# A change to a kernel

A Trainium2 kernel in raw Bass for eight cores. Each change is traced through the code before it is run; then its result is given, and at the end why.

## The inputs

From the reference program:

~~~python
D_MODEL = 1024
BATCH = 8
SEQ = 2048
DEPTH = 1
DEC_BATCH = 16
DEC_SEQ = 2048
HEAD_DIM = 64
N_HEADS_A = 8
N_HEADS_B = 8
WIDTH_A = N_HEADS_A * HEAD_DIM
WIDTH_B = N_HEADS_B * HEAD_DIM
DILATED_PATTERNS = ((128, 1), (512, 4), (2048, 16))
ROPE_THETA = 500000.0
ROPE_DIM = HEAD_DIM // 4
GRID_W = 64
NA_ROWS_MAX = 8
NA_COLS = 16
NA_COL_BLOCK = NA_COLS
NA_COL_SPAN = 2 * NA_COLS
RPB_ROWS = 2 * NA_ROWS_MAX - 1
RPB_COLS = 2 * NA_COLS - 1
D_FF = 2816
CONV_W = 3
EPS = 1e-6
NEG_INF = -1e30
IN_SPLITS = (WIDTH_A, 2 * WIDTH_A, 3 * WIDTH_A, 3 * WIDTH_A + WIDTH_B,
             3 * WIDTH_A + 2 * WIDTH_B, 3 * WIDTH_A + 3 * WIDTH_B, 3 * WIDTH_A + 3 * WIDTH_B + D_MODEL)
IN_COLS = 3 * WIDTH_A + 3 * WIDTH_B + 2 * D_MODEL
def setup_inputs(seed: int = 0) -> dict:
    key = jax.random.key(seed)
    ks = jax.random.split(key, 20)
    D, L = D_MODEL, DEPTH
    def nrm(k, shape, scale):
        return jax.random.normal(k, shape, jnp.float32) * scale
    return {
        "x_prompt": nrm(ks[0], (BATCH, SEQ, D), 1.0),
        "x_sample": nrm(ks[1], (DEC_BATCH, DEC_SEQ, D), 1.0),
        "c_prompt": nrm(ks[2], (BATCH, D), 1.0),
        "c_sample": nrm(ks[3], (DEC_BATCH, D), 1.0),
        "w_ada": nrm(ks[4], (L, D, 6 * D), 0.5 * D ** -0.5),
        "b_ada": nrm(ks[5], (L, 6 * D), 0.02),
        "g_mix_pre": 1.0 + nrm(ks[6], (L, D), 0.05),
        "g_mix_post": 1.0 + nrm(ks[7], (L, D), 0.05),
        "g_ffn_pre": 1.0 + nrm(ks[8], (L, D), 0.05),
        "g_ffn_post": 1.0 + nrm(ks[9], (L, D), 0.05),
        "w_in": nrm(ks[10], (L, D, IN_COLS), D ** -0.5),
        "rpb": nrm(ks[11], (L, N_HEADS_B, RPB_ROWS, RPB_COLS), 0.1),
        "w_branch_a": nrm(ks[12], (L, WIDTH_A, D), WIDTH_A ** -0.5),
        "w_branch_b": nrm(ks[13], (L, WIDTH_B, D), WIDTH_B ** -0.5),
        "w_out": nrm(ks[14], (L, D, D), D ** -0.5),
        "w_up": nrm(ks[15], (L, D, 2 * D_FF), D ** -0.5),
        "conv_w": nrm(ks[16], (L, CONV_W, 2 * D_FF), CONV_W ** -0.5),
        "conv_b": nrm(ks[17], (L, 2 * D_FF), 0.02),
        "w_down": nrm(ks[18], (L, D_FF, D), D_FF ** -0.5),
    }
~~~

## The kernel

This version passes the check below. Parts that the changes do not touch are left out, as marked.

~~~python
import contextlib
import numpy as np
import concourse.bass as bass
import concourse.mybir as mybir
from concourse.bass_utils import run_bass_kernel_spmd
F32 = mybir.dt.float32
BF16 = mybir.dt.bfloat16
AF = mybir.ActivationFunctionType
ALU = mybir.AluOpType
S = 2048
D = 1024
NSEQ = 3
NEG = -240000.0
EPS = 1e-6
RES = tuple(4 * (p % 4) + p // 4 for p in range(16))
def _rope_tables():
    half = 8
# ... lines 18 to 37 left out
def _b_tables():
    at, rows, cols, ok, n = {}, [], [], [], 0
    rk, ck = np.repeat(np.arange(8), 16), np.tile(np.arange(16), 8)
    for cb in (0, 1, 3):
        for kb in (0, 1, 3):
            (c0, c1), (r0, r1) = B_COLS[cb], B_ROWS[kb]
            qc = np.repeat(np.arange(c0, c1), r1 - r0)
            qr = np.tile(np.arange(r0, r1), c1 - c0)
            kc, kr = 16 * cb + ck, 8 * kb + rk
            cs, rs = np.clip(qc - 8, 0, 48), np.clip(qr - 4, 0, 24)
            v = (kc[:, None] >= cs) & (kc[:, None] < cs + 16) & (kr[:, None] >= rs) & (kr[:, None] < rs + 8)
            rows.append(np.clip(kr[:, None] - qr + 7, 0, 14))
            cols.append(np.clip(kc[:, None] - qc + 15, 0, 30))
            ok.append(v)
            at[B_KIND[cb], B_KIND[kb]] = n
            n += len(qc)
# ... lines 54 to 60 stand in the diff
    return np.ascontiguousarray(v.reshape(nch, 128).T)
class Fills:
    def __init__(self):
        self.count = [0] * 8
        self.told = [0] * 8
        self.at = {}
    def put(self, key, bank, tells=True, frees=True):
        self.at[key] = (bank, self.count[bank])
# ... lines 69 to 107 left out
GROUPS = (b_groups(), a_groups())
NG = (len(GROUPS[0]), len(GROUPS[1]))
PAIR_COLS = [[sum(unit[4] for unit in groups[n]) for n in range(0, len(groups), 2)] for groups in GROUPS]
assert all(sum(unit[4] for unit in groups[n + 1]) == cols for groups, pairs in zip(GROUPS, PAIR_COLS) for n, cols in zip(range(0, len(groups), 2), pairs))
DONE = [[max(i for i, g in enumerate(groups) if any(piece[0] == b for unit in g for piece in unit[6])) + 1 for b in range(4)] for groups in GROUPS]
FIRST = [min(i for i, g in enumerate(GROUPS[1]) if g[0][0] == order) for order in range(3)]
# ... lines 114 to 124 stand in the diff
    return s * 8 * (NG[0] + NG[1]) + mixer * 8 * NG[0] + n
def mod_fills(s, place):
    ch = MOD_PLACES.get(place) if s == 0 else None
    return [] if ch is None else [("modT", ch - 1)] * (ch > 4) + [("mod", ch)] * (ch < 12)
def plan():
    F = Fills()
    for ch in range(4):
        F.put(("mod", ch), 2 * ch)
        F.put(("modT", ch), 2 * ch + 1)
    for q in range(16):
        F.put(("ln", 0, 0, q), q % 8)
    for s in range(NSEQ):
        for mixer in range(2):
# ... lines 138 to 142 left out
            def mod(place):
# ... lines 144 to 175 left out
        for tcn in range(5):
# ... lines 177 to 203 left out
def build():
# ... lines 205 to 209 left out
    consts_d = dram("consts", [128, NCC])
    sp_d = dram("sp", [128, NSP])
    G_d = dram("G", [8, 128, NTB])
    wada_d = dram("w_ada", [12, 128, 4096])
    wqkv_d = dram("w_qkv", [2, 128, 12288])
# ... lines 215 to 221 left out
    tab_d = dram("tab", [8, 128, NTB], "Internal", BF16)
    rden_d = dram("rden_rows", [2, S], "Internal")
    cs_d = dram("cos_sin_rows", [128, 2 * S], "Internal", BF16)
    v_d = dram("v_rows", [2, S, 768], "Internal", BF16)
    A = nc.alloc_sbuf_tensor
    identb = A("identb", [128, 128], BF16)
    identf = A("identf", [128, 128], F32)
    band = A("band", [128, 640], BF16)
# ... lines 230 to 236 left out
    def at(name, off, shape, dt):
        return nc.alloc_sbuf_tensor_at(name, shape, dt, offset=ARENA + off)
# ... lines 239 to 247 left out
    wv = [at("w_v_b", 32768, [128, 4096], BF16), at("w_v_a", 139264, [128, 4096], BF16)]
    wqk = at("w_qk", 147456, [128, 8192], BF16)
    v1 = [at("v_near%d" % i, 139264 + 6144 * i, [128, 16 * 192], BF16) for i in range(2)]
    v4 = [at("v_mid%d" % i, 151552 + 6144 * i, [128, 16 * 192], BF16) for i in range(2)]
    sums = [at("sums%d" % i, off, [128, S], F32) for i, off in enumerate((163840, 172032, 57344))]
    rdenb = at("rden", 180224, [128, S], F32)
    num, den = sums[0:2], rdenb
    tabs = [at("table%d" % i, off, [128, NTB], BF16) for i, off in enumerate((188416, 194560, 49152))]
    expb = [at("exp%d" % i, 200704 + 2048 * i, [128, 1024], BF16) for i in range(NEXP)]
    ra = [at("rot%d" % i, 163840 + 8192 * i, [128, S], BF16) for i in range(2)]
# ... lines 258 to 267 stand in the diff
    wout = at("w_out", 139264, [128, 8192], BF16)
    mg = [at("merged0", 90112, [128, 4096], BF16), at("merged1", 155648, [128, 4096], BF16)]
    XM_AT = (176128, 180224, 196608, 126976, 131072, 135168)
    xm = [at("x_merge%d" % i, XM_AT[i], [128, D], F32) for i in range(6)]
    g1t, a2t, b2t = [at(n, 163840 + 4096 * i, [128, D], F32) for i, n in enumerate(("g1", "a2", "b2"))]
# ... lines 273 to 290 left out
    def bankap(b, off, dims, p0=0, np_=128):
        return bass.AP(PS, p0 * 4096 + b * 512 + off, [[4096, np_]] + [list(x) for x in dims])
    def tap(t, row, off, dims, p0=0, np_=128):
        return bass.AP(t, p0 * row + off, [[row, np_]] + [list(x) for x in dims])
    F = plan()
    st = contextlib.ExitStack()
    sem = lambda name: st.enter_context(nc.semaphore(name))
    s_full = [sem("bank%d_full" % b) for b in range(8)]
    s_free = [sem("bank%d_free" % b) for b in range(8)]
    def full(key):
        return s_full[F[key][0]], F["told", key] + 1
    def freed(key):
        b, g = F[key]
        return s_free[b], g + 1
# ... lines 305 to 316 stand in the diff
    s_vst, s_vsa = [sem("v_row_stored%d" % i) for i in range(4)], [sem("v_rows_a_stored%d" % i) for i in range(4)]
    s_vb, s_va, s_kc = [sem("v_b_loaded%d" % i) for i in range(4)], [sem("v_near_loaded%d" % i) for i in range(2)], [sem("k_mid_reordered"), sem("k_near_reordered")]
    s_vm = [[sem("v_mid%d_loaded%d" % (c, i)) for c in range(4)] for i in range(2)]
    s_pv, s_att, s_atta = sem("pv_done"), sem("att_b_written"), sem("att_a_written")
    s_ln, s_rdena = sem("log_den_a"), sem("rden_a_ready")
    s_drow, s_rrow, s_rst, s_rden = sem("den_row_gathered"), sem("den_row_inverted"), sem("rden_row_stored"), [sem("rden_spread%d" % e) for e in range(2)]
    s_wab, s_gw, s_wo = sem("w_ab_loaded"), [sem("w_gate_loaded%d" % c) for c in range(8)], sem("w_out_loaded")
    s_sig, s_mul, s_mg = sem("sigmoid_ready"), sem("gated"), sem("merged_ready")
    s_esq, s_erms, s_erstd, s_en, s_y1 = sem("res_squares"), sem("res_rms"), sem("res_rstd"), sem("res_normed"), sem("y_ready")
    s_x1st, s_xf = [sem("x1_stored%d" % i) for i in range(6)], [sem("x1_loaded%d" % i) for i in range(2)]
    s_upv, s_ctr, s_right = sem("up_ready"), sem("conv_centre"), sem("conv_done")
    s_gelu, s_gT = sem("gelu_ready"), sem("gT_ready")
    s_wup, s_wdn0, s_wdn1 = [sem("w_up_loaded%d" % i) for i in range(3)], sem("w_down_loaded0"), sem("w_down_loaded1")
    s_dn, s_y = sem("down_ready"), [sem("y_stored%d" % i) for i in range(2)]
# ... lines 331 to 342 left out
        return bass.AP(x_d, (s * S + RES[q]) * D, [[16 * D, 128], [1, D]])
    def y_tile(s, q):
# ... lines 345 to 358 stand in the diff
        return xm[q % 6] if which else x0[q] if s == 0 else xn
# ... lines 360 to 371 stand in the diff
            for k in range(8):
                i = pe.matmul(bank(b, sub * 3, 3), lhsT=w[:, k * 512 + sub * 128:k * 512 + sub * 128 + 128], rhs=silub[:, k * 3:k * 3 + 3],
                              start=(k == 0), stop=(k == 7), skip_group_check=True)
        i.then_inc(s_full[b], 1)
    def pe_modT(pe, ch):
        b, g = F["modT", ch]
        pe.wait_ge(s_col, ch + 1)
        if g:
            pe.wait_ge(s_free[b], g)
        pe.transpose(out=bank(b, 0, 128, 0, 12), in_=colb[ch % 2][:], identity=identf[:]).then_inc(s_full[b], 1)
    def pe_mod_place(pe, s, place):
        for what, ch in mod_fills(s, place):
            if what == "mod":
# ... lines 385 to 387 left out
    def pe_ln(pe, s, which, q):
        n = ln_index(s, which, q)
        b, g = F["ln", s, which, q]
        pe.wait_ge(s_hb, n + 1)
        if g:
            pe.wait_ge(s_free[b], g)
        for j in range(8):
            i = pe.transpose(out=tap(PSh, 8192, b * 1024 + j * 128, [(1, 128)]), in_=hb[n % 2][:, j * 128:(j + 1) * 128], identity=identb[:])
        i.then_inc(s_full[b], 1)
    def pe_v(pe, s, mixer):
        pe.wait_ge(s_wv[mixer], 16 * (s + 1))
        for r in range(16):
# ... lines 400 to 402 left out
            if g:
                pe.wait_ge(s_free[b], g)
# ... lines 405 to 407 left out
                pe.wait_ge(s_y1, s * 16 - (0, 2, 1)[b // 2])
            for k in range(8):
# ... lines 410 to 416 stand in the diff
                if g:
                    pe.wait_ge(s_free[b], g)
                for k in range(8):
                    w = ((hp * 2 + qk) * 8 + k) * 128
                    i = pe.matmul(bank(b), lhsT=wqk[:, w:w + 128], rhs=hT[:, k * S + tcn * 512:k * S + tcn * 512 + 512],
# ... lines 422 to 425 left out
    def pe_rot(pe, s, qk):
        pe.wait_ge(s_ra[qk], (128, 64)[qk] * (s + 1))
        for c in range(4):
            b, g = F["rot", s, qk, c]
            if g:
                pe.wait_ge(s_free[b], g)
            pe.matmul(bank(b), lhsT=swapb[:], rhs=ra[qk][:, c * 512:(c + 1) * 512], start=True, stop=True).then_inc(s_full[b], 1)
    def pe_scores(pe, s, mixer, n):
        h, i = n // NG[mixer], n % NG[mixer]
        hp, e = h // 2, h % 2
        b, g = F["sc", s, mixer, n]
        pe.wait_ge(s_free[b], g)
        if mixer == 0 and i == 0:
            pe.wait_ge(*table_loaded(s, h))
        if mixer == 1 and e == 0 and i in FIRST[1:]:
            pe.wait_ge(s_kc[FIRST.index(i) == 1], s * 4 + hp + 1)
        col = 0
# ... lines 443 to 449 stand in the diff
            mm.then_inc(s_full[b], 1)
    def pe_weighted(pe, s, mixer, n, touched):
        h, i = n // NG[mixer], n % NG[mixer]
        hp, e = h // 2, h % 2
# ... lines 454 to 463 left out
        ex = expb[group_index(s, mixer, n) // 2 % NEXP]
        col = n % 2 * 512
        for order, _, block, queries, nq, mask, pieces in GROUPS[mixer][i]:
            v = (v16, v1[hp % 2], v4[hp % 2])[order] if mixer else vb
            row, v0 = (3072, block * 192) if order else (12288, block * 768 + hp * 192) if mixer else (12288, (hp * 16 + block) * 192)
            for b, p0, np_, (o0, odims) in pieces:
                first = b not in touched
                if first:
                    touched.add(b)
                    pe.wait_ge(s_free[b], F["acc", s, mixer, h, b][1])
# ... lines 474 to 476 left out
        mm.then_inc(s_pv, 1)
# ... lines 478 to 484 left out
        for hp in range(4):
# ... lines 486 to 507 left out
    def pe_wo(pe, s, q):
        tcn, tt = q // 4, q % 4
# ... lines 510 to 513 left out
        for hf in range(2):
            b, g = F["wo", s, q, hf]
            pe.wait_ge(s_free[b], g)
# ... lines 517 to 520 left out
    def pe_merge(pe, s):
        pe.wait_ge(s_wab, 16 * (s + 1))
        for tcn in range(4):
            for what, c in merge_fills(tcn):
                b, g = F[what, s, tcn, c]
                pe.wait_ge(s_free[b], g)
                if what in ("a", "b"):
                    x = int(what == "b")
                    if tcn == c == 0:
                        pe.wait_ge(*att_written(s, 1 - x, 7))
# ... lines 531 to 553 left out
    def pe_ffn(pe, s):
        for j in range(22):
            u = s * 22 + j
            pe.wait_ge(s_wup[u % 3], 16 * ((u - u % 3) // 3 + 1))
            for half in range(2):
                for c in range(2):
                    if u:
                        pe.wait_ge(s_right, 6 * (u - 1) + 3 * half + 2 * c + 1)
# ... lines 562 to 596 left out
        for ch in range(4):
# ... lines 598 to 609 left out
    def act_modT(act, ch):
        b, _ = F["modT", ch]
        act.wait_ge(*full(("modT", ch)))
        if ch >= 2:
            act.wait_ge(s_parst[ch % 2], 48 * (ch // 2))
        act.activation(out=rowb[ch % 2][:], in_=bank(b, 0, 128, 0, 12), func=AF.Identity).then_inc(s_free[b], 1)
        act.wait_ge(*freed(("modT", ch)))
        for q in range(3):
            act.dma_start(out=bass.AP(par_d, (ch // 2 * NSEQ + q) * D + ch % 2 * 512, [[128, 4], [1, 128]]),
                          in_=rowb[ch % 2][4 * q:4 * q + 4, :]).then_inc(s_parst[ch % 2], 16)
    def act_ln_square(act, s, which, q):
# ... lines 621 to 633 left out
        act.activation(out=stat[:, 4 + c:5 + c], in_=stat[:, c:c + 1], func=AF.Identity if which else AF.Sqrt, scale=1.0 / D, bias=epsb[:, 0:1]).then_inc(s_lrms, 1)
    def ln_key(n):
        return n // 32, n // 16 % 2, n % 16
    def act_ln_write(act, s, which, q):
        b, _ = F["ln", s, which, q]
        act.wait_ge(*full(("ln", s, which, q)))
        act.activation(out=tap(hT, 8 * S, q * 128, [(S, 8), (1, 128)]), in_=tap(PSh, 8192, b * 1024, [(128, 8), (1, 128)]),
                       func=AF.Identity).then_inc(s_free[b], 1)
    def act_q(act, s, mixer):
        for hp in range(4):
            for tcn in range(4):
                key = ("qk", s, mixer, hp, 0, tcn)
                b, _ = F[key]
                act.wait_ge(*full(key))
# ... lines 648 to 654 stand in the diff
    def act_v(act, s):
        act.wait_ge(s_pad, 10 * s + 10)
        for r in range(16):
            b, _ = F["v", s, 1, r]
            act.wait_ge(*full(("v", s, 1, r)))
            act.activation(out=tap(v16, 12288, r * 768, [(192, 4), (128, 2), (1, 64)]), in_=bankap(b, 0, [(128, 4), (64, 2), (1, 64)]),
                           func=AF.Identity).then_inc(s_free[b], 1)
    def act_exp(act, s, mixer, n):
        b, _ = F["sc", s, mixer, n]
        p = group_index(s, mixer, n) // 2
        act.wait_ge(*full(("sc", s, mixer, n + 1)))
# ... lines 666 to 672 stand in the diff
            for e in range(2):
                for b in (2 * k, 2 * k + 1):
                    act.wait_ge(*freed(("acc", s, 1, 2 * hp + e, b)))
            act.activation(out=half, in_=half, func=AF.Ln).then_inc(s_ln, 1)
        else:
            act.wait_ge(s_ln, 2 * (s * 4 + hp) + k - 1)
            act.activation(out=half, in_=half, func=AF.Exp, scale=-1.0).then_inc(s_rdena, 1)
# ... lines 680 to 690 stand in the diff
        for n in range(0, 8 * NG[mixer], 2):
            act_exp(act, s, mixer, n)
            if n in extra:
                act_rden(act, s, *extra[n])
# ... lines 695 to 702 stand in the diff
        c = 16 + n % 4
        if n >= 4:
# ... lines 705 to 707 left out
        act.activation(out=stat[:, 4 + c:5 + c], in_=stat[:, c:c + 1], func=func, scale=1.0 / D, bias=epsb[:, 0:1]).then_inc(s_erms, 1)
    def act_wo(act, s, q):
        for hf in range(2):
            act.wait_ge(*full(("wo", s, q, hf)))
        act_epilogue(act, s * 32 + q, bank(F["wo", s, q, 0][0], 0, 1024), AF.Identity)
    def act_merge(act, s):
        for tcn in range(4):
            for c in range(8):
# ... lines 716 to 718 left out
                for x, what in enumerate(("ga", "gb")):
                    b, _ = F[what, s, tcn, c]
                    act.wait_ge(*full((what, s, tcn, c)))
                    act.activation(out=sig[(c % 2) * 2 + x][:], in_=bank(b), func=AF.Sigmoid).then_inc(s_free[b], 1)
# ... lines 723 to 742 left out
        ch = isg * 22 + j
        return [spt[:, o + ch:o + ch + 1] for o in (SP_CW0, SP_CW1, SP_CW2, SP_CB)]
    def act_centre(act, u, half, c):
        w0, w1, w2, cb = convs(u % 22, half)
        t = tg if half else tv[u % 2]
        act.wait_ge(s_upv, 4 * u + 2 * half + c + 1)
        act.activation(out=t[:, c * 1024:(c + 1) * 1024], in_=bank(4 * half + 2 * c, 0, 1024), func=AF.Identity, scale=w1, bias=cb).then_inc(s_ctr, 1)
    def act_gelu(act, u):
        for c, (at_, dims) in enumerate(HALVES):
            act.wait_ge(s_right, 6 * u + 5 + c)
            act.activation(out=tap(tg, S, at_, dims), in_=tap(tg, S, at_, dims), func=AF.Gelu_apprx_tanh).then_inc(s_gelu, 1)
# ... lines 754 to 785 left out
        for ch in range(4):
# ... lines 787 to 805 left out
    def dve_mod(dve, ch):
        part, ch0 = ch // 2, ch * 4
        b, _ = F["mod", ch]
        c = colb[ch % 2]
        dve.wait_ge(*full(("mod", ch)))
        if ch >= 2:
            dve.wait_ge(*full(("modT", ch - 2)))
        dims = [(4, 3), (1, 4)]
        gain = {1: SP_GPRE, 2: SP_GPOST, 4: SP_FPRE, 5: SP_FPOST}.get(part)
        dve.tensor_tensor(out=tap(c, 12, 0, dims), in0=bankap(b, 0, [(1, 3), (3, 4)]), in1=tap(spt, NSP, SP_BADA + ch0, [(0, 3), (1, 4)]),
                          op=ALU.add).then_inc(s_free[b], 1)
        dve.wait_ge(*freed(("mod", ch)))
        if gain is None:
            dve.tensor_copy(out=c[:], in_=c[:]).then_inc(s_col, 1)
        else:
            dve.scalar_tensor_tensor(out=tap(c, 12, 0, dims), in0=tap(c, 12, 0, dims), scalar=1.0 if part in (1, 4) else 0.0,
                                     in1=tap(spt, NSP, gain + (ch % 2) * 4, [(0, 3), (1, 4)]), op0=ALU.add, op1=ALU.mult).then_inc(s_col, 1)
    def dve_ln(dve, s, which, q):
# ... lines 824 to 834 left out
        if n >= 2:
            dve.wait_ge(s_hb, n - 1)
            dve.wait_ge(*full(("ln",) + ln_key(n - 2)))
# ... lines 838 to 851 stand in the diff
        dve.wait_ge(*full(("v", s, 0, r)))
        if r == 0:
# ... lines 854 to 856 left out
        dve.tensor_copy(out=tap(vrow, 3072, r % 4 * 768, [(192, 4), (128, 2), (1, 64)]),
                        in_=bankap(b, 0, [(128, 4), (64, 2), (1, 64)])).then_inc(s_free[b], 1)
    def dve_k(dve, s, mixer):
        for hp in range(4):
            for tcn in range(4):
                key = ("qk", s, mixer, hp, 1, tcn)
                b, _ = F[key]
                dve.wait_ge(*full(key))
                if mixer == 0:
                    i = dve.tensor_copy(out=tap(kt[hp], S, tcn, [(512, 4), (16, 32), (4, 4)]), in_=bankap(b, 0, [(1, 4), (4, 32), (128, 4)]))
# ... lines 867 to 874 stand in the diff
        dve.wait_ge(s_ra[qk], (128, 64)[qk] * (s + 1))
        for c in range(4):
# ... lines 877 to 881 left out
            dve.tensor_tensor(out=ropt[0][:, p0:p0 + 512], in0=ra[qk][:, lo:hi], in1=csb[:, lo:hi], op=ALU.mult).then_inc(s_rp1, 1)
            dve.wait_ge(*full(("rot", s, qk, c)))
            dve.tensor_tensor(out=ropt[1][:, p0:p0 + 512], in0=bank(b), in1=csb[:, S + lo:S + hi], op=ALU.mult).then_inc(s_free[b], 1)
            dve.wait_ge(s_rp1, m + 1)
# ... lines 886 to 896 stand in the diff
        dve.reciprocal(out=den_row(h), in_=den_row(h)).then_inc(s_rrow, 1)
# ... lines 898 to 904 stand in the diff
        dve.wait_ge(s_pv, group_index(s, 1, h * NG[1] + DONE[1][b]))
        if b == 0:
            if hp:
                dve.wait_ge(*att_written(s, 1, 2 * hp - 2))
            else:
                dve.wait_ge(*att_written(s, 0, 7))
        for t, p0 in ((den, 64 - 64 * e), (num[hp % 2], 64 * e)):
            i = dve.tensor_copy(out=t[64 * e:64 * e + 64, b * 512:(b + 1) * 512], in_=bank(b, 0, 512, p0, 64))
        i.then_inc(s_free[b], 1)
    def dve_att_a(dve, s, hp):
        dve.wait_ge(s_rdena, 2 * (s * 4 + hp + 1))
        dve.tensor_tensor(out=att[1][:, hp * S:(hp + 1) * S], in0=num[hp % 2][:], in1=den[:], op=ALU.mult).then_inc(s_atta, 1)
    def dve_mixer(dve, s, mixer):
# ... lines 918 to 950 stand in the diff
        c = 16 + n % 4
        if n % 32 >= 16:
# ... lines 953 to 955 left out
        dve.scalar_tensor_tensor(out=src, in0=src, scalar=stat[:, 8 + c:9 + c], in1=gt[:], op0=ALU.mult, op1=ALU.mult).then_inc(s_en, 1)
        dve.wait_ge(s_en, n + 1)
    def dve_gated(dve, s, tcn, c):
# ... lines 959 to 961 left out
        dve.tensor_tensor(out=mg[tcn % 2][:, c * 512:(c + 1) * 512], in0=sig[o][:], in1=sig[o + 1][:], op=ALU.add).then_inc(s_mg, 1)
    def dve_merge(dve, s):
        for tcn in range(4):
# ... lines 965 to 967 left out
            for c in range(8):
# ... lines 969 to 971 left out
                if c == 0 and tcn >= 2:
                    dve.wait_ge(*full(("wo", s, (tcn - 2) * 4 + 3, 1)))
# ... lines 974 to 978 left out
    def dve_gate(dve, s, tcn, c, x):
# ... lines 980 to 982 left out
        dve.wait_ge(*full((y, s, tcn, c)))
        dve.wait_ge(*freed((g, s, tcn, c)))
        dve.tensor_tensor(out=t[:], in0=bank(b), in1=t[:], op=ALU.mult).then_inc(s_free[b], 1)
    def dve_merge_tail(dve, s, tcn, c):
        for kind, tt in MERGE_TAIL.get(c, ()):
            if kind == "wo":
# ... lines 989 to 994 left out
                for hf in range(2):
                    x1 = xm[q % 6][:, hf * 512:hf * 512 + 512]
                    dve.tensor_tensor(out=x1, in0=bank(b + hf), in1=x1, op=ALU.add).then_inc(s_free[b + hf], 1)
# ... lines 998 to 1003 left out
    def dve_taps(dve, u, half):
# ... lines 1005 to 1009 left out
        dve.wait_ge(s_ctr, 4 * u + 2 * half + 2)
# ... lines 1011 to 1014 left out
        dve.wait_ge(s_right, 6 * u + 3 * half + 1)
# ... lines 1016 to 1019 left out
    def dve_ffn(dve, s):
# ... lines 1021 to 1024 left out
        for q in range(16):
# ... lines 1026 to 1032 left out
            dve.tensor_tensor(out=xf[q % 2][:], in0=bank(2 * (q % 3), 0, 1024), in1=xf[q % 2][:], op=ALU.add).then_inc(s_y1, 1)
# ... lines 1034 to 1037 left out
        for ch in range(4):
# ... lines 1039 to 1049 left out
    def pool_times(pool, u):
        j = u % 22
        for c, (at_, dims) in enumerate(HALVES):
            pool.wait_ge(s_gelu, 2 * u + c + 1)
            pool.wait_ge(s_right, 6 * u + c + 2)
            pool.tensor_tensor(out=tap(gT, 22 * S, j * S + at_, dims), in0=tap(tg, S, at_, dims), in1=tap(tv[u % 2], S, at_, dims), op=ALU.mult).then_inc(s_gT, 1)
    def pool_att(pool, s, h):
        pool.wait_ge(s_rden[h % 2], 16 * (s * 4 + h // 2 + 1))
        pool.wait_ge(s_pad, 10 * s + 9)
        if s or h:
            pool.wait_ge(s_att, s * 8 + h)
        normalised(pool, s, h).then_inc(s_att, 1)
    def pool_mixers(pool, s):
        pool.dma_start(out=wqk[:], in_=wqkv_d.ap()[0][:, 4096:12288]).then_inc(s_wqk, 16)
        if s == 0:
            pool.wait_ge(s_hb, 16)
        pool.memset(tap(vrow, 3072, 64, [(192, 16), (1, 64)]), 1.0).then_inc(s_pad, 1)
        for hp in range(4):
            for e in range(2):
# ... lines 1069 to 1114 stand in the diff
                pool.dma_start(out=wab[:], in_=wab_d.ap()).then_inc(s_wab, 16)
        pool.wait_ge(s_pv, group_index(s, 1, 6 * NG[1]))
        for c in range(5):
            pool.dma_start(out=gw[c][:], in_=wgate_d.ap()[c]).then_inc(s_gw[c], 16)
    def pool_k_mid(pool, s, hp):
        if hp >= 2:
            pool.wait_ge(s_pv, group_index(s, 1, (2 * hp - 2) * NG[1]))
        pool.tensor_copy(out=k4[hp % 2][:], in_=tap(kt[hp], S, 0, [(512, 4), (1, 128), (128, 4)])).then_inc(s_kc[0], 1)
    def pool_k_near(pool, s, hp):
        if hp >= 1:
            pool.wait_ge(s_pv, group_index(s, 1, (2 * hp - 1) * NG[1] + FIRST[1] + 8))
        pool.tensor_copy(out=k1[:], in_=tap(kt[hp], S, 0, [(1, 128), (128, 4), (512, 4)])).then_inc(s_kc[1], 1)
# ... lines 1127 to 1137 left out
        for tcn in range(1, 4):
# ... lines 1139 to 1153 left out
    def pool_ffn(pool, s):
# ... lines 1155 to 1170 left out
        if s + 1 < NSEQ:
            pool.dma_start(out=wv[0][:], in_=wqkv_d.ap()[0][:, 0:4096]).then_inc(s_wv[0], 16)
    def pool_program(pool):
        for t, c0, n in ((identb, C_ID, 128), (band, C_BAND, 640), (swapb, C_SW, 128)):
            pool.dma_start(out=t[:], in_=consts_d.ap()[:, c0:c0 + n]).then_inc(s_cstb, 16)
        for ch in range(4):
            pool.dma_start(out=wada[ch][:], in_=wada_d.ap()[ch]).then_inc(s_ada[ch], 16)
        pool.wait_ge(*full(("mod", 0)))
        pool.wait_ge(s_ab1, 32)
        pool.dma_start(out=wv[0][:], in_=wqkv_d.ap()[0][:, 0:4096]).then_inc(s_wv[0], 16)
        pool.wait_ge(s_eps, 2)
        n = 0
        for s in range(NSEQ):
            pool_mixers(pool, s)
            pool_attention_a(pool, s)
            pool.wait_ge(s_pv, group_index(s, 1, 8 * NG[1]))
# ... lines 1187 to 1190 left out
            pool.wait_ge(*full(("b", s, 3, 7)))
# ... lines 1192 to 1199 left out
    def sp_start(sp):
        for dst, src in ((identf, consts_d.ap()[:, C_ID:C_ID + 128]), (spt, sp_d.ap())):
            sp.dma_start(out=dst[:], in_=src).then_inc(s_cst, 16)
        for q in range(16):
# ... lines 1204 to 1218 stand in the diff
            sp.dma_start(out=bass.AP(v_d, RES[r] * 768, [[16 * 768, 32], [512 * 768, 4], [1, 768]]),
                         in_=vrow[:, r % 4 * 768:r % 4 * 768 + 768]).then_inc(s_vst[r % 4], 16)
        else:
            sp.dma_start(out=bass.AP(v_d, (S + RES[r]) * 768, [[16 * 768, 128], [1, 768]]),
                         in_=v16[:, r * 768:r * 768 + 768]).then_inc(s_vsa[r // 4], 16)
# ... lines 1224 to 1231 stand in the diff
            sp.wait_ge(s_hb, 16)
# ... lines 1233 to 1266 stand in the diff
            sp.wait_ge(s_rden[e], 16 * (s * 4 + h // 2))
        sp.wait_ge(s_rrow, s * 8 + h + 1)
        sp.dma_start(out=bass.AP(rden_d, e * S, [[16, 128], [1, 16]]), in_=den_row(h)).then_inc(s_rst, 16)
    def sp_den_spread(sp, s, h):
        e = h % 2
        if h >= 2:
            sp.wait_ge(*att_written(s, 0, h - 2))
        sp.wait_ge(s_rst, 16 * (s * 8 + h + 1))
        sp.dma_start(out=rdenb[64 * e:64 * e + 64, :], in_=bass.AP(rden_d, e * S, [[0, 64], [1, S]])).then_inc(s_rden[e], 16)
    def sp_rope(sp, s):
        sp.wait_ge(s_pv, group_index(s, 0, 8 * NG[0]))
        sp.wait_ge(s_csd, 16)
        sp.dma_start(out=csb[:], in_=cs_d.ap()).then_inc(s_cs, 16)
        sp.wait_ge(*att_written(s, 0, 7))
        for qk in (1, 0):
# ... lines 1282 to 1303 left out
        sp.dma_start(out=tap(v4[hp % 2], 3072, c * 768, [(192, 4), (1, 192)]),
                     in_=bass.AP(v_d, (S + c) * 768 + hp * 192, [[4 * 768, 128], [512 * 768, 4], [1, 192]])).then_inc(s_vm[hp % 2][c], 16)
    def sp_values_a(sp, s):
        sp.wait_ge(*full(("v", s, 1, 15)))
        for hp in range(2):
# ... lines 1309 to 1312 left out
    def sp_values_of(sp, s, hp):
        if hp >= 2:
            sp.wait_ge(s_pv, group_index(s, 1, (2 * hp - 2) * NG[1]))
        for c in range(4) if hp else ():
            sp_v_mid(sp, s, hp, c)
        sp.dma_start(out=tap(v1[hp % 2], 3072, 0, [(192, 16), (1, 192)]),
                     in_=bass.AP(v_d, S * 768 + hp * 192, [[768, 128], [128 * 768, 16], [1, 192]])).then_inc(s_va[hp % 2], 16)
    def sp_merge(sp, s):
        sp.wait_ge(*att_written(s, 1, 7))
# ... lines 1322 to 1335 left out
    def sp_ffn(sp, s):
# ... lines 1337 to 1342 left out
        for q in range(16):
            if s + 1 < NSEQ:
                if q:
                    sp.wait_ge(s_hb, ln_index(s + 1, 0, q))
# ... lines 1347 to 1357 left out
        sp.dma_start(out=y_tile(s, q), in_=xf[q % 2][:]).then_inc(s_y[q % 2], 16)
# ... lines 1359 to 1381 left out
def _prep(x_prompt, x_sample, c_prompt, c_sample, w_ada, b_ada, g_mix_pre, g_mix_post, g_ffn_pre, g_ffn_post,
          w_in, rpb, w_branch_a, w_branch_b, w_out, w_up, conv_w, conv_b, w_down):
    f = lambda a: np.ascontiguousarray(np.asarray(a, dtype=np.float32))
    xs = np.concatenate([f(x_prompt), f(x_sample)], axis=0)
    cs = np.concatenate([f(c_prompt), f(c_sample)], axis=0)
    COS, SIN = _rope_tables()
    consts = np.zeros((128, NCC), np.float32)
    consts[:, C_ID:C_ID + 128] = np.eye(128, dtype=np.float32)
# ... lines 1390 to 1398 stand in the diff
    spb[:, SP_FPRE:SP_FPRE + 8] = _fm(f(g_ffn_pre)[0], 8)
    spb[:, SP_FPOST:SP_FPOST + 8] = _fm(f(g_ffn_post)[0], 8)
# ... lines 1401 to 1406 left out
    def rows(w, n):
        return w.reshape(n, 128, -1).transpose(1, 0, 2)
    wi = rows(f(w_in)[0], 8)
    together = np.concatenate([np.arange(16, 64), np.arange(16), np.arange(64, 128)])
    w_qkv = []
    for o in (1536, 0):
        qk = wi[:, :, o:o + 1024].reshape(128, 8, 2, 4, 128)
        qk = (qk if o else qk[..., together]).transpose(0, 3, 2, 1, 4).reshape(128, 8192)
        w_qkv.append(np.concatenate([wi[:, :, o + 1024:o + 1536].reshape(128, 4096), qk], axis=1))
    wg = wi[:, :, 3072:5120].reshape(128, 8, 2, 8, 128).transpose(3, 0, 2, 1, 4).reshape(8, 128, 2048)
    wab = np.concatenate([rows(f(w_branch_a)[0], 4).reshape(128, 4096), rows(f(w_branch_b)[0], 4).reshape(128, 4096)], axis=1)
# ... lines 1418 to 1441 left out
~~~

## The check

Each version is built for the chip and then run in the instruction-level simulator with its race detector on. The run must end, and the outputs must be finite and agree with the reference within bounds. A version can fail by a data race, a semaphore race, a deadlock, NaN or inf, wrong values, a read of memory that it has not written, or a refusal by the build. The simulator fills memory that was never written with NaN and refuses most reads of bytes that still belong to an earlier tile.

## Change 1, to the kernel above

~~~diff
--- before.py
+++ after.py
@@ -54,7 +54,7 @@
     return at, np.concatenate(rows, 1), np.concatenate(cols, 1), np.concatenate(ok, 1)
 B_AT, B_RREL, B_CREL, B_OK = _b_tables()
 NTB = B_OK.shape[1]
-C_ID, C_BAND, C_COS, C_SIN, C_M, C_SW, NCC = 0, 128, 768, 2816, 4864, 4864 + NTB, 4992 + NTB
+C_ID, C_BAND, C_COS, C_SIN, C_SW, NCC = 0, 128, 768, 2816, 4864, 4992
 SP_GPRE, SP_GPOST, SP_FPRE, SP_FPOST, SP_BADA, SP_CW0, SP_CW1, SP_CW2, SP_CB, SP_C = 0, 8, 16, 24, 32, 80, 124, 168, 212, 256
 NSP = 280
 def _fm(v, nch):
@@ -114,11 +114,10 @@
 LOOK = 4
 RDEN_AT = (2, 4, 6, 8)
 NEXP = 3
-ATT_BETWEEN = {7: (1, 2), 8: (3, 4), 9: (5, 6), 10: (7,)}
 DN0 = 16
 HALVES = ((0, ((1536, 2), (1, 512))), (512, ((1, 1024),)))
 PROJ_BANKS = (6, 7, 2, 3, 4, 5, 0, 1)
-MOD_PLACES = {("qk", 0): 4, ("head", 0, 1): 5, ("head", 0, 3): 6, ("head", 0, 5): 7, ("head", 0, 7): 8, ("qk", 1): 9, ("v", 1): 10, ("head", 1, 0): 11, ("head", 1, 2): 12}
+MOD_PLACES = {("v", 0): 4, ("qk", 0): 5, ("head", 0, 1): 6, ("qk", 1): 7, ("v", 1): 8, ("head", 1, 0): 9, ("head", 1, 1): 10, ("head", 1, 2): 11, ("head", 1, 3): 12}
 QK_ORDER = ([(hp, qk) for hp in range(4) for qk in range(2)], [(hp, qk) for qk in (1, 0) for hp in range(4)])
 ROT_Q = 5
 def group_index(s, mixer, n):
@@ -258,10 +257,8 @@
     ropt = [at("rot_product%d" % i, 180224 + 4096 * i, [128, S // 2], F32) for i in range(2)]
     csb = at("cos_sin", 188416, [128, 2 * S], BF16)
     wada = [at("w_ada%d" % i, 32768 + 8192 * i, [128, 4096], BF16) for i in range(4)]
-    wada_late = [at("w_ada_late%d" % i, 49152 + 8192 * i, [128, 4096], BF16) for i in range(2)]
+    wada_late = [at("w_ada_late%d" % i, off, [128, 4096], BF16) for i, off in enumerate((40960, 57344))]
     x0 = [at("x_first%d" % i, 65536 + 4096 * i, [128, D], F32) for i in range(16)]
-    tabm, tabg = at("table_limits", 163840, [128, NTB], F32), [at("table_bias%d" % i, 176128 + 12288 * i, [128, NTB], F32) for i in range(2)]
-    tabo = at("table_out", 57344, [128, NTB], BF16)
     wab = at("w_ab", 65536, [128, 8192], BF16)
     GW_AT = (81920, 86016, 98304, 102400, 106496, 114688, 118784, 122880)
     gw = [at("w_gate%d" % c, GW_AT[c], [128, 2048], BF16) for c in range(8)]
@@ -305,12 +302,12 @@
     COMPUTE = ("pe", "act", "dve")
     s_bar = {e: sem("stage_end_" + e) for e in COMPUTE}
     s_cst, s_cstb, s_eps, s_silu = sem("consts_loaded"), sem("consts_bf16_loaded"), sem("eps_ready"), sem("silu_ready")
-    s_ada, s_adal = [sem("w_ada_loaded%d" % i) for i in range(4)], [sem("w_ada_late_loaded%d" % i) for i in range(2)]
+    s_ada, s_adal = [sem("w_ada_loaded%d" % i) for i in range(4)], sem("w_ada_late_loaded")
     s_col, s_parst = sem("mod_col_ready"), [sem("par_stored%d" % i) for i in range(2)]
     s_ab1, s_g1, s_g2 = sem("a1_b1_loaded"), sem("g1_a2_b2_loaded"), sem("g2_loaded")
     s_x0, s_xn, s_xm = [sem("x_first_loaded%d" % i) for i in range(16)], sem("x_next_loaded"), [sem("x_merge_loaded%d" % i) for i in range(6)]
     s_lsq, s_lrms, s_lrstd, s_lmul, s_hb = sem("ln_squares"), sem("ln_rms"), sem("ln_rstd"), sem("ln_scaled"), sem("h_rows_ready")
-    s_tabm, s_tabg, s_tabo, s_tabst, s_tab = sem("limits_loaded"), [sem("bias_loaded%d" % i) for i in range(2)], sem("table_ready"), sem("table_stored"), [sem("table_loaded%d" % i) for i in range(3)]
+    s_tabst, s_tab = [sem("table_stored%d" % i) for i in range(3)], [sem("table_loaded%d" % i) for i in range(3)]
     s_wv, s_wqk = [sem("w_v_b_loaded"), sem("w_v_a_loaded")], sem("w_qk_loaded")
     s_pad = sem("zeros_and_ones")
     s_csd, s_cs, s_ra, s_rp1, s_rp, s_rotk, s_rotq = sem("cos_sin_rounded"), sem("cos_sin_loaded"), [sem("rot_loaded%d" % i) for i in range(2)], sem("rope_products"), sem("rope_rows"), sem("rope_k_stored"), sem("rope_q_stored")
@@ -345,14 +342,12 @@
         return bass.AP(y_d, (s * S + RES[q]) * D, [[16 * D, 128], [1, D]])
     def att_written(s, mixer, h):
         return (s_atta, s * 4 + h // 2 + 1) if mixer else (s_att, s * 8 + h + 1)
-    def table_slot(s, h):
-        return h % 3 if s else h % 2
     def table_loaded(s, h):
-        i = table_slot(s, h)
-        before = 0 if s == 0 else (4, 4, 0)[i] + (s - 1) * (3, 3, 2)[i]
-        return s_tab[i], 16 * (before + h // (3 if s else 2) + 1)
-    def sums_of(s, h):
-        return sums[h % (3 if s else 2)]
+        return s_tab[h % 3], 16 * (s * (3, 3, 2)[h % 3] + h // 3 + 1)
+    def sums_of(h):
+        return sums[h % 3]
+    def late_slot(ch):
+        return wada_late[ch >= 7]
     def den_row(h):
         return stat[:, 32 + 16 * (h % 2):48 + 16 * (h % 2)]
     def xsrc(s, which, q):
@@ -360,12 +355,12 @@
     def rows_of(d, part, s):
         return bass.AP(d, (part * NSEQ + s) * D, [[0, 128], [1, D]])
     def pe_mod(pe, ch):
-        w = wada[ch] if ch < 4 else wada_late[ch % 2]
+        w = wada[ch] if ch < 4 else late_slot(ch)
         b, g = F["mod", ch]
         if ch < 4:
             pe.wait_ge(s_ada[ch], 16)
         else:
-            pe.wait_ge(s_adal[ch % 2], 16 * (ch // 2 - 1))
+            pe.wait_ge(s_adal, 16 * (ch - 3))
         if g:
             pe.wait_ge(s_free[b], g)
         for sub in range(4):
@@ -410,7 +405,7 @@
                 i = pe.matmul(bank(b), lhsT=hT[:, k * S + r * 128:k * S + r * 128 + 128], rhs=wv[mixer][:, k * 512:(k + 1) * 512], start=(k == 0), stop=(k == 7))
             i.then_inc(s_full[b], 1)
     def pe_qk(pe, s, mixer):
-        pe.wait_ge(s_wqk, 16 * (2 * s + mixer + 1))
+        pe.wait_ge(s_wqk, 48 * s + (48 if mixer else 16))
         for hp, qk in QK_ORDER[mixer]:
             for tcn in range(4):
                 b, g = F["qk", s, mixer, hp, qk, tcn]
@@ -443,7 +438,7 @@
         for order, block, _, queries, nq, (m0, mdims), pieces in GROUPS[mixer][i]:
             keys = (kt[hp], k1, k4[hp % 2])[order]
             pe.matmul(bank(b, col, nq), lhsT=keys[:, block * 128:(block + 1) * 128], rhs=tap(qt[hp][e], S, *queries), start=True, stop=False, skip_group_check=True)
-            add = tap(band, 640, m0, mdims) if mixer else tap(tabs[table_slot(s, h)], NTB, m0, mdims)
+            add = tap(band, 640, m0, mdims) if mixer else tap(tabs[h % 3], NTB, m0, mdims)
             mm = pe.matmul(bank(b, col, nq), lhsT=identb[:], rhs=add, start=False, stop=True, skip_group_check=True)
             col += nq
         if n % 2:
@@ -648,7 +643,7 @@
                 for e in range(2):
                     if mixer == 0:
                         i = act.activation(out=tap(qt[hp][e], S, 32 * tcn, [(512, 4), (128, 4), (1, 32)], 64 * e, 64),
-                                           in_=bankap(b, 0, [(1, 4), (128, 4), (4, 32)], 64 * e, 64), func=AF.Identity)
+                                           in_=bankap(b, 0, [(1, 4), (128, 4), (4, 32)], 64 * e, 64), func=AF.Identity, scale=0.125)
                     else:
                         i = act.activation(out=qt[hp][e][64 * e:64 * e + 64, tcn * 512:tcn * 512 + 512], in_=bank(b, 0, 512, 64 * e, 64), func=AF.Identity)
                 i.then_inc(s_free[b], 1)
@@ -666,7 +661,7 @@
         if p >= NEXP:
             act.wait_ge(s_pv, 2 * (p - NEXP + 1))
         cols = PAIR_COLS[mixer][n // 2 % (NG[mixer] // 2)]
-        act.activation(out=tap(expb[p % NEXP], 1024, 0, [(512, 2), (1, cols)]), in_=bankap(b, 0, [(512, 2), (1, cols)]), func=AF.Exp, scale=0.125).then_inc(s_free[b], 1)
+        act.activation(out=tap(expb[p % NEXP], 1024, 0, [(512, 2), (1, cols)]), in_=bankap(b, 0, [(512, 2), (1, cols)]), func=AF.Exp, scale=0.125 if mixer else 1.0).then_inc(s_free[b], 1)
     def act_rden(act, s, hp, k):
         half = den[:, k % 2 * 1024:k % 2 * 1024 + 1024]
         if k < 2:
@@ -680,11 +675,13 @@
     def act_mixer(act, s, mixer):
         if mixer == 1 and s == 0:
             act_q(act, s, 1)
-            act_modT(act, 8)
+            act_modT(act, 6)
             act_v(act, s)
-            act_modT(act, 9)
+            act_modT(act, 7)
         else:
             act_q(act, s, mixer)
+            if s == 0:
+                act_modT(act, 4)
             if mixer:
                 act_v(act, s)
         extra = {(2 * hp + 2) * NG[1] + RDEN_AT[k]: (hp, k) for hp in range(3) for k in range(4)} if mixer else {}
@@ -695,8 +692,6 @@
             j = n - LOOK
             if s == 0 and j >= 0 and j % NG[mixer] == 0 and ("head", mixer, j // NG[mixer] - 1) in MOD_PLACES:
                 act_modT(act, MOD_PLACES["head", mixer, j // NG[mixer] - 1] - 1)
-        if s == 0 and ("head", mixer, 7) in MOD_PLACES:
-            act_modT(act, MOD_PLACES["head", mixer, 7] - 1)
         for k in range(4) if mixer else ():
             act_rden(act, s, 3, k)
     def act_epilogue(act, n, src, func):
@@ -838,14 +833,6 @@
         dve.scalar_tensor_tensor(out=tmp[:], in0=src[:], scalar=stat[:, 8 + c:9 + c], in1=at_[:], op0=ALU.mult, op1=ALU.mult).then_inc(s_lmul, 1)
         dve.wait_ge(s_lmul, n + 1)
         dve.tensor_tensor(out=hb[n % 2][:], in0=tmp[:], in1=bt_[:], op=ALU.add).then_inc(s_hb, 1)
-    def dve_table(dve, h):
-        if h == 0:
-            dve.wait_ge(s_tabm, 16)
-            dve.wait_ge(*full(("modT", 3)))
-        dve.wait_ge(s_tabg[h % 2], 16 * (h // 2 + 1))
-        if h:
-            dve.wait_ge(s_tabst, 16 * h)
-        dve.scalar_tensor_tensor(out=tabo[:], in0=tabg[h % 2][:], scalar=8.0, in1=tabm[:], op0=ALU.mult, op1=ALU.min).then_inc(s_tabo, 1)
     def dve_v(dve, s, r):
         b, _ = F["v", s, 0, r]
         m = s * 16 + r
@@ -867,8 +854,6 @@
                 else:
                     i = dve.tensor_copy(out=kt[hp][:, tcn * 512:tcn * 512 + 512], in_=bank(b))
                 i.then_inc(s_free[b], 1)
-                if s == 0 and mixer == 0 and tcn == 3:
-                    dve_table(dve, 4 + hp)
     def dve_rope(dve, s, qk):
         if qk == 1:
             dve.wait_ge(s_cs, 16 * (s + 1))
@@ -886,11 +871,10 @@
             dve.wait_ge(*freed(("rot", s, qk, c)))
             dve.tensor_tensor(out=ra[qk][:, lo:hi], in0=ropt[0][:, p0:p0 + 512], in1=ropt[1][:, p0:p0 + 512], op=ALU.add).then_inc(s_rp, 1)
     def dve_copy(dve, s, h, b):
-        slots = 3 if s else 2
         dve.wait_ge(s_pv, group_index(s, 0, h * NG[0] + DONE[0][b]))
-        if b == 0 and h >= slots:
-            dve.wait_ge(*att_written(s, 0, h - slots))
-        dve.tensor_copy(out=tap(sums_of(s, h), S, b * 512, [(32, 4), (128, 4), (1, 32)]),
+        if b == 0 and h >= 3:
+            dve.wait_ge(*att_written(s, 0, h - 3))
+        dve.tensor_copy(out=tap(sums_of(h), S, b * 512, [(32, 4), (128, 4), (1, 32)]),
                         in_=bankap(b, 0, [(128, 4), (32, 4), (1, 32)])).then_inc(s_free[b], 1)
     def dve_invert(dve, s, h):
         dve.wait_ge(s_drow, 16 * (s * 8 + h + 1))
@@ -898,7 +882,7 @@
     def normalised(pool, s, h):
         hp, e = h // 2, h % 2
         return pool.tensor_tensor(out=tap(att[0], 4 * S, hp * S, [(1, 4), (512, 4), (4, 128)], 64 * e, 64),
-                                  in0=sums_of(s, h)[64 * e:64 * e + 64, :].rearrange("p (a b c) -> p a b c", a=4, b=4),
+                                  in0=sums_of(h)[64 * e:64 * e + 64, :].rearrange("p (a b c) -> p a b c", a=4, b=4),
                                   in1=rdenb[64 * e:64 * e + 64, :].rearrange("p (a b c) -> p a b c", a=4, b=4), op=ALU.mult)
     def dve_copy_a(dve, s, h, b):
         hp, e = h // 2, h % 2
@@ -918,33 +902,29 @@
         if mixer == 0:
             for r in range(16):
                 dve_v(dve, s, r)
-                if s == 0 and r % 4 == 3:
-                    dve_table(dve, r // 4)
+            if s == 0:
+                dve_mod(dve, 4)
             dve_k(dve, s, 0)
             if s == 0:
-                dve_mod(dve, 4)
+                dve_mod(dve, 5)
         else:
             dve_k(dve, s, 1)
             if s == 0:
-                dve_mod(dve, 9)
+                dve_mod(dve, 7)
             for qk in (1, 0):
                 dve_rope(dve, s, qk)
             if s == 0:
-                dve_mod(dve, 10)
+                dve_mod(dve, 8)
         for h in range(8):
-            if h > 0 and ("mod", MOD_PLACES.get(("head", mixer, h - 1))) in mod_fills(s, ("head", mixer, h - 1)):
-                dve_mod(dve, MOD_PLACES["head", mixer, h - 1])
-            if mixer:
-                if h and h % 2 == 0:
-                    dve_att_a(dve, s, h // 2 - 1)
-                for b in range(4):
-                    dve_copy_a(dve, s, h, b)
-                continue
+            if mixer and h and h % 2 == 0:
+                dve_att_a(dve, s, h // 2 - 1)
             for b in range(4):
-                dve_copy(dve, s, h, b)
-            dve_invert(dve, s, h)
-        if s == 0 and ("head", mixer, 7) in MOD_PLACES:
-            dve_mod(dve, MOD_PLACES["head", mixer, 7])
+                (dve_copy_a if mixer else dve_copy)(dve, s, h, b)
+            for what, ch in mod_fills(s, ("head", mixer, h)):
+                if what == "mod":
+                    dve_mod(dve, ch)
+            if mixer == 0:
+                dve_invert(dve, s, h)
         if mixer:
             dve_att_a(dve, s, 3)
     def dve_normed(dve, n, src, gt):
@@ -1069,46 +1049,57 @@
                 pool.wait_ge(s_pad, 10 * s + 1 + 2 * hp + e)
                 pool.memset(qt[hp][e][64 - 64 * e:128 - 64 * e, :], 0.0).then_inc(s_pad, 1)
         if s == 0:
-            for ch in range(4, 12):
-                if ch == 5:
-                    pool.wait_ge(s_tabst, 128)
-                else:
-                    pool.wait_ge(*full(("mod", 3 if ch == 4 else ch - 2)))
-                if ch == 11:
-                    pool_ones_far(pool, s)
-                pool.dma_start(out=wada_late[ch % 2][:], in_=wada_d.ap()[ch]).then_inc(s_adal[ch % 2], 16)
-                for h in ATT_BETWEEN.get(ch, ()):
-                    pool_att(pool, s, h)
-                if ch == 4:
-                    pool.dma_start(out=cs_d.ap(), in_=consts_d.ap()[:, C_COS:C_COS + 2 * S]).then_inc(s_csd, 16)
-                if ch == 6:
-                    pool_weights_a(pool, s)
-                    pool_att(pool, s, 0)
-        else:
-            pool_weights_a(pool, s)
-            for h in range(8):
-                pool_att(pool, s, h)
-    def pool_weights_a(pool, s):
+            pool_late(pool, 4)
+            for h in range(2):
+                pool.dma_start(out=tabs[h][:], in_=G_d.ap()[h]).then_inc(s_tab[h], 16)
+            pool_late(pool, 5)
+            pool.dma_start(out=tabs[2][:], in_=G_d.ap()[2]).then_inc(s_tab[2], 16)
+            pool.dma_start(out=cs_d.ap(), in_=consts_d.ap()[:, C_COS:C_COS + 2 * S]).then_inc(s_csd, 16)
+            pool_late(pool, 6)
         pool.wait_ge(*full(("qk", s, 0, 3, 1, 3)))
-        pool.dma_start(out=wqk[:], in_=wqkv_d.ap()[1][:, 4096:12288]).then_inc(s_wqk, 16)
+        pool_wqk_a(pool, 0)
         for i in range(4):
             pool.wait_ge(s_vst[i], 16 * (4 * s + 4))
-        pool.dma_start(out=wv[1][:], in_=wqkv_d.ap()[1][:, 0:4096]).then_inc(s_wv[1], 16)
+        for h in range(8):
+            if s == 0 and h < 5:
+                pool.wait_ge(s_pv, group_index(0, 0, (h + 1) * NG[0]))
+                pool.wait_ge(s_tabst[h % 3], 16 * (h // 3 + 1))
+                pool.dma_start(out=tabs[h % 3][:], in_=G_d.ap()[h + 3]).then_inc(s_tab[h % 3], 16)
+            if s == 0 and h == 4:
+                pool.wait_ge(*full(("mod", 6)))
+            pool_att(pool, s, h)
+            if h == 0:
+                pool_wqk_a(pool, 1)
+            if h == 2:
+                pool.dma_start(out=wv[1][:], in_=wqkv_d.ap()[1][:, 0:4096]).then_inc(s_wv[1], 16)
+            if s == 0 and h == 5:
+                pool_late(pool, 7)
+    def pool_late(pool, ch):
+        pool.wait_ge(*full(("mod", ch - 1)))
+        pool.dma_start(out=late_slot(ch)[:], in_=wada_d.ap()[ch]).then_inc(s_adal, 16)
+    def pool_wqk_a(pool, half):
+        pool.dma_start(out=wqk[:, half * 4096:half * 4096 + 4096], in_=wqkv_d.ap()[1][:, 4096 + half * 4096:8192 + half * 4096]).then_inc(s_wqk, 16)
     def pool_ones_far(pool, s):
         pool.wait_ge(s_pv, group_index(s, 0, 8 * NG[0]))
         pool.wait_ge(s_pad, 10 * s + 9)
         pool.wait_ge(*att_written(s, 0, 7))
         pool.memset(tap(v16, 12288, 64, [(192, 64), (1, 64)]), 1.0).then_inc(s_pad, 1)
     def pool_attention_a(pool, s):
-        if s:
-            pool_ones_far(pool, s)
+        pool_ones_far(pool, s)
+        if s == 0:
+            pool_late(pool, 8)
         pool.wait_ge(s_rotk, 64 * (s + 1))
         pool.wait_ge(s_rp, 8 * (s + 1))
         pool_k_mid(pool, s, 0)
         pool_k_near(pool, s, 0)
         pool_k_mid(pool, s, 1)
+        if s == 0:
+            pool_late(pool, 9)
+            pool_late(pool, 10)
         for hp in range(1, 4):
             pool_k_near(pool, s, hp)
+            if s == 0 and hp == 1:
+                pool_late(pool, 11)
             if hp < 3:
                 pool_k_mid(pool, s, hp + 1)
             if hp == 2:
@@ -1204,15 +1195,6 @@
             if q == 4:
                 sp.wait_ge(s_ab1, 32)
             sp.dma_start(out=x0[q][:], in_=x_tile(0, q)).then_inc(s_x0[q], 16)
-        sp.dma_start(out=tabm[:], in_=consts_d.ap()[:, C_M:C_M + NTB]).then_inc(s_tabm, 16)
-        sp.dma_start(out=tabg[0][:], in_=G_d.ap()[0]).then_inc(s_tabg[0], 16)
-        sp.wait_ge(s_hb, 16)
-        sp.dma_start(out=tabg[1][:], in_=G_d.ap()[1]).then_inc(s_tabg[1], 16)
-    def sp_table_out(sp, h):
-        sp.wait_ge(s_tabo, h + 1)
-        sp.dma_start(out=tab_d.ap()[h], in_=tabo[:]).then_inc(s_tabst, 16)
-        if h < 6:
-            sp.dma_start(out=tabg[h % 2][:], in_=G_d.ap()[h + 2]).then_inc(s_tabg[h % 2], 16)
     def sp_v_row(sp, s, mixer, r):
         sp.wait_ge(*freed(("v", s, mixer, r)))
         if mixer == 0:
@@ -1224,8 +1206,6 @@
     def sp_values_b(sp, s):
         for r in range(16):
             sp_v_row(sp, s, 0, r)
-            if s == 0 and r % 4 == 3:
-                sp_table_out(sp, r // 4)
         for i in range(4):
             sp.wait_ge(s_vst[i], 16 * (4 * s + 4))
         if s == 0:
@@ -1233,34 +1213,38 @@
         for hp in range(4):
             sp.dma_start(out=tap(vb, 12288, hp * 3072, [(192, 16), (1, 192)]),
                          in_=bass.AP(v_d, hp * 192, [[768, 128], [128 * 768, 16], [1, 192]])).then_inc(s_vb[hp], 16)
-        if s == 0:
-            for h in range(4, 8):
-                sp_table_out(sp, h)
     def sp_table(sp, s, h):
-        slots = 3 if s else 2
-        if h >= slots:
-            sp.wait_ge(s_pv, group_index(s, 0, (h - slots + 1) * NG[0]))
-        sp.dma_start(out=tabs[table_slot(s, h)][:], in_=tab_d.ap()[h]).then_inc(s_tab[table_slot(s, h)], 16)
+        if h >= 3:
+            sp.wait_ge(s_pv, group_index(s, 0, (h - 2) * NG[0]))
+        else:
+            for i in range(3):
+                sp.wait_ge(s_tabst[i], 16 * (3, 3, 2)[i])
+        sp.dma_start(out=tabs[h % 3][:], in_=tab_d.ap()[h]).then_inc(s_tab[h % 3], 16)
+    def sp_table_store(sp, h):
+        sp.wait_ge(*table_loaded(0, h))
+        sp.dma_start(out=tab_d.ap()[h], in_=tabs[h % 3][:]).then_inc(s_tabst[h % 3], 16)
     def sp_tables(sp, s):
-        if s == 0:
-            sp.wait_ge(s_tabst, 128)
-        slots = 3 if s else 2
-        for h in range(slots):
-            sp_table(sp, s, h)
+        for h in range(3):
+            if s:
+                sp_table(sp, s, h)
+            else:
+                sp_table_store(sp, h)
         for h in range(8):
             sp_den_gather(sp, s, h)
-            if h + slots < 8:
-                sp_table(sp, s, h + slots)
+            if s and h + 3 < 8:
+                sp_table(sp, s, h + 3)
             if h:
                 sp_den_spread(sp, s, h - 1)
             sp_den_store(sp, s, h)
+            if s == 0 and 1 <= h and h + 2 < 8:
+                sp_table_store(sp, h + 2)
         sp_den_spread(sp, s, 7)
     def sp_den_gather(sp, s, h):
         for b in range(4):
             sp.wait_ge(*freed(("acc", s, 0, h, b)))
         if h >= 2:
             sp.wait_ge(s_rst, 16 * (s * 8 + h - 1))
-        sp.dma_start(out=den_row(h), in_=tap(sums_of(s, h), S, 0, [(16, 128), (1, 16)], 64 - 64 * (h % 2), 1)).then_inc(s_drow, 16)
+        sp.dma_start(out=den_row(h), in_=tap(sums_of(h), S, 0, [(16, 128), (1, 16)], 64 - 64 * (h % 2), 1)).then_inc(s_drow, 16)
     def sp_den_store(sp, s, h):
         e = h % 2
         if h >= 2:
@@ -1390,9 +1374,9 @@
     consts[:, C_BAND:C_BAND + 640] = _band_tables()
     consts[:, C_COS:C_COS + S] = COS
     consts[:, C_SIN:C_SIN + S] = SIN
-    consts[:, C_M:C_M + NTB] = np.where(B_OK, 1e30, NEG)
     consts[:, C_SW:C_SW + 128] = np.eye(128, dtype=np.float32)[np.arange(128) ^ 8]
-    G = np.ascontiguousarray(f(rpb)[0][:, B_RREL, B_CREL])
+    outside = np.full((8, 1), NEG, np.float32)
+    G = np.ascontiguousarray(np.concatenate([f(rpb)[0].reshape(8, 465), outside], axis=1)[:, np.where(B_OK, B_RREL * 31 + B_CREL, 465)])
     spb = np.zeros((128, NSP), np.float32)
     spb[:, SP_GPRE:SP_GPRE + 8] = _fm(f(g_mix_pre)[0], 8)
     spb[:, SP_GPOST:SP_GPOST + 8] = _fm(f(g_mix_post)[0], 8)
~~~

### Trace

1. Hunks, in order.
- Constants: the `C_M` block is dropped; `NCC` becomes 4992.
- `ATT_BETWEEN` is removed and `MOD_PLACES` is reassigned, now with `("v", 0): 4`.
- `wada_late` moves to 40960 and 57344; `tabm`, `tabg` and `tabo` go.
- `s_adal` becomes one semaphore; `s_tabst` becomes three; `s_tabm`, `s_tabg` and `s_tabo` go.
- Tables and sums use `h % 3` in every sequence; `late_slot` is new.
- `pe_mod`, `pe_qk` and `pe_scores` get new waits or slots.
- `act_q` scales mixer B queries by 0.125; `act_exp` uses 1.0 for mixer B.
- `act_mixer` and `dve_mixer` get the new mod order; `dve_table` is removed.
- Pool loads late weights and bias tables and interleaves the attention products; `wqk` arrives in halves.
- SP stores rounded tables to `tab_d` in sequence 0.
- `_prep` folds the mask into `G`.

2. Values. Before: exp(0.125·(qk + min(8·bias, limit))), masked at -240000·0.125 = -30000. After: exp(0.125·qk + bias), masked at -240000. Valid entries match apart from rounding, and masked ones still give zero. `B_RREL * 31 + B_CREL` is at most 14·31+30 = 464, so index 465 is the outside column. The shape of `G` stays [8, 128, NTB].

3. `s_wqk`. Each sequence adds 16 for mixer B and 32 for the two halves. `48 * s + 16` and `48 * s + 48` both require every transfer issued so far. Both halves follow `full(("qk", s, 0, 3, 1, 3))`, the last mixer-B read of `wqk`. The waits name the right counts.

4. `s_adal`. `pool_late(ch)` waits `full(("mod", ch - 1))`, and that matmul waited for load ch-1, so a single load is in flight. `16 * (ch - 3)` gives 16 for ch 4 and 128 for ch 11. Slot reuse (4, 5, 6 at 40960; 7 to 11 at 57344) is guarded by the same full wait. The first load lands on `wada[1]`, already read before mod 3 completed.

5. Mod order. PE: mod 4 at v; modT 4, mod 5 at qk; modT 5, mod 6 at head 1; modT 6, mod 7 at qk A; then 8 at v A, 9 to 11 at heads 0 to 2, modT 11 at head 3. DVE and ACT run the same sequence. The call site of `("v", 0)` in `plan()` and the PE program is left out.

6. Could the tables deadlock in sequence 0? Pool loads 0, 1, 2, then table h+3 before `pool_att(h)`. Table 3 needs head 0 weighted and store 0. Table 4 follows `pool_att(0)`, which needs spread 0, issued by SP at h=1 ahead of `sp_table_store(sp, 3)`. Table 6 at h=3 needs `s_tabst[0]` ≥ 32, the store of table 3 from SP's h=1. Table 7 at h=4 needs spread 3, issued at SP's h=4, and `s_tabst[1]` ≥ 32. SP's store 7 at h=5 waits for that load only. No cycle appears.

7. First table loads. `tabs[0]` and `tabs[1]` at 188416 and 194560 lie where `tabg[1]` used to be loaded behind `s_hb` 16. Pool waits `s_hb` 16 earlier in `pool_mixers`, so that removed SP wait has its counterpart. `tabs[2]` at 49152 covers `wada[2]`, whose read preceded mod 3.

8. Does `sums[2]` collide with late slot 1? Both occupy 57344 to 65536. Head 5 uses `sums[2]`. Pool issues `pool_att(5)`, whose `in0=sums_of(h)` reads it, and then `pool_late(pool, 7)`, whose DMA overwrites it. The only wait between is `full(("mod", 6))`, already met at h=4. `s_att` ≥ 6 is waited only inside `pool_att(6)`, after the DMA is issued. The Trainium skill's GPSIMD page states that completion gates only whatever waits on the instruction's semaphore. Issue order therefore does not show the read finished before the weights land. This is an unordered read and write.

9. Are the table stores finished before their tiles are reused? Stores 0 to 4 are: Pool waits `s_tabst[h % 3]` ≥ 16·(h//3+1) before loading h+3. Stores 5, 6 and 7 have no such later load. Store 6 is issued at SP's h=4 and reads `tabs[0]` from 188416. Store 7 is issued at h=5 and reads `tabs[1]` from 194560.

10. The next writer there is `csb` at 188416, 2·2048·2 = 8192 bytes, up to 196608, covering `tabs[0]` and the first 2048 bytes of `tabs[1]`. `sp_rope` waits `s_pv`, `s_csd` ≥ 16, then `sp.dma_start(out=csb[:], ...)`. `s_pv` shows that PE has read the tables; it says nothing about a DMA reading them. Full counts 48, 48, 32 of `s_tabst` are waited only in `sp_table`, for sequences 1 and 2.

11. Could an intermediate chain supply that order? SP's later gathers, spreads and stores wait on bank frees, `s_rst`, `s_rrow`, `s_att` and `s_rden`, none raised by store 6 or 7. Same queue is no substitute: the skill's DMA page states that nothing orders DMAs across the 16 engines and that the completion semaphore is the available ordering. The kernel acts on this elsewhere: `sp_den_gather` waits `s_rst` before overwriting a `den_row` that an earlier SP DMA read. Before the change, `tab_d` was filled from `tabo`, and `tabs` were read only by PE, so `s_pv` sufficed. The suspicion becomes a second unordered pair.

12. Remaining places. `pool_att(4)` is preceded by `full(("mod", 6))`, releasing late slot 0. The table reload in sequence 1 waits all `s_tabst` counts before reading `tab_d`. `wv[1]` at h=2 still follows the `s_vst` waits. `dve_copy` for h ≥ 3 waits for product h-3, including in sequence 0. These stay ordered.

13. Weighing. No deadlock or numeric fault was found. Two pairs lack ordering: the product of head 5 against late weights 7, and table stores 6 and 7 against the `csb` load. Both are missing dependencies on every schedule, although the transfers may be far apart in time. The first is met earlier and needs Pool compute to be unordered with Pool's own DMA; the second stands independently. The forecast is a data race.

Verdict before the run: it fails with a data race (chance of passing: 14 in 100).

### Result

The version failed with a data race.

~~~text
RaceCondition: Single-core race (core 0)
WRITE(w_ada_late1_91) without proper synchronization with prior op READ(sums2_73) which is Pool instruction #43, but this WRITE is only synchronized with Pool instructions through #42. The current op is SDMA packets on SWDGE queue 0 (qPoolDynamic) engines 0,1,2,3,4,5,6,7,8,9,10,11,12,13,14,15 (#24 on engine 0).
Prior Instruction I-32184 :  PL TensorTensor out=[dt.bfloat16@att_b_44_set+528384:[[8192, 64], [1, 4], [4, 512]]] in=[dt.float32@sums2_73_set+131072:[[2048, 64], [1, 2048]], dt.float32@rden_74_set+131072:[[2048, 64], [1, 2048]]] op=AluOpType.mult  update:S[att_b_written]++1
Current Instruction I-32186 :  PL DMACopy out=[dt.bfloat16@w_ada_late1_91_set:[[4096, 128], [1, 4096]]] in=[dt.float32@w_ada_set+3670016:[[4096, 128], [1, 4096]]] queue=qPoolDynamic mode=Copy oob_is_err=True cce_op=AluOpType.bypass single_packet=False ant_dge_precooked=False  update:S[w_ada_late_loaded]+=16
~~~

## Why change 1 failed

Another version passed the same check. Against the failing version (the hunks that bear on the fault; 4 others are left out):

~~~diff
--- before.py
+++ after.py
@@ -1072,7 +1072,7 @@
                 pool_wqk_a(pool, 1)
             if h == 2:
                 pool.dma_start(out=wv[1][:], in_=wqkv_d.ap()[1][:, 0:4096]).then_inc(s_wv[1], 16)
-            if s == 0 and h == 5:
+            if s == 0 and h == 6:
                 pool_late(pool, 7)
     def pool_late(pool, ch):
         pool.wait_ge(*full(("mod", ch - 1)))
~~~

Rule, from the GPSIMD skill page and the message: issue order alone does not show that a Pool instruction issued earlier is finished; a wait that covers it or an explicit drain does.

`sums[2]` and `wada_late[1]` both start at 57344 and span 8192 bytes. In sequence 0, head 5 now uses `sums[h % 3]`, that is `sums[2]`. `pool_att(5)` (I-32184) reads it; then `if s == 0 and h == 5: pool_late(pool, 7)` issues the load (I-32186) over it. Between the two, Pool waits only `full(("mod", 6))`, already met at h == 4. `pool_att(5)` itself waited `s_att` ≥ 5, so order reached product 4, likely the message's #42; product 5 is #43.

Before the change, sequence 0 alternated `sums[0]` and `sums[1]` only, which kept the overlap harmless.

The repair uses `h == 6`. `pool_att(6)` waits `s_att` ≥ 6, product 5's increment, and reads `sums[0]`. The load then follows a finished read: a cure.

Harm on a chip is not shown (not run). Head 5 covers 64 partitions, counted from the operand's start, so Q7 cores 0 to 3 work. The skill lets a core go on once its own share is done, and a pair of Q7 cores writes SWDGE descriptors; whether the load may start while other cores still read is not shown.

The trace in hindsight. The forecast was right. Step 8 decided it, naming the pair, the addresses and the missing `s_att` ≥ 6 wait, as the message confirms.

Step 11 is false: "Same queue is no substitute". The stores read `tabs`, and the DMA skill page says a later descriptor's completion on one queue of one engine shows that earlier ones finished reading. Stores 6 and 7 (128 partitions, k = 16) precede `sp_den_store(sp, s, 7)`, also k = 16 on SP; `sp_den_spread(sp, s, 7)` waits `s_rst` ≥ 128 before `csb` is loaded.

Step 13 is false: "Two pairs lack ordering"; one does. The printed hunk of the passing version does not touch that `csb` order; its four other hunks are not shown.

Step 8's "waited only inside `pool_att(6)`" is true of Pool alone: `sp_den_spread(sp, s, 7)` also waits `s_att` ≥ 6, on SP, which does not hold Pool's load.

Step 5 rests on left-out call sites.

To carry over. When a change rotates a buffer through one more slot, list what else shares its bytes, and check that a Pool-issued DMA over them comes behind a Pool wait that covers the reading Pool instruction, or behind an explicit drain. For a DMA that reads SBUF, a later full completion on the same queue and engines already shows the read is over.
